# Two-sequence encoder: convolution branch, bidirectional gated linear attention, gated merge

A Trainium2 kernel in Tile, and a series of changes to it. Each change is traced through the code, then its result is given.

For each sequence, `projections` multiplies weight tiles with the activations held in `mv`; `fast` forms each pair of output tiles from seven block products, and there every fp32 operand is split into a high and a low F32R part. The convolution results, queries, keys, values, gates and decays go to DRAM tiles such as `ta_d`, `g_d`, `k_d` and `t_d`, and `mixers` reads them back, except the gates that `merge` takes, for `attention` and for the dense products that it interleaves with the heads. TensorE accumulates in three PSUM pools, ScalarE and VectorE evacuate and split, and the sync and scalar queues carry the loads and stores. SBUF tiles share slots by tag: 18 for `big`, 6 for `small`, 4 for `w` and 6 for `raw`. Generators such as `decays`, `gates` and `prepare` are stepped between the matmul groups, and Tile derives the semaphores from the order of the accesses in the code.

## The inputs

The reference program's inputs, by name, type and shape:

~~~text
x_prompt: float32 [1, 1024, 1024]
x_sample: float32 [1, 1024, 1024]
c_prompt: float32 [1, 1024]
c_sample: float32 [1, 1024]
w_ada: float32 [1, 1024, 3072]
b_ada: float32 [1, 3072]
norm_g: float32 [1, 1024]
w_in: float32 [1, 1024, 9248]
conv_w: float32 [1, 3, 1024]
conv_b: float32 [1, 1024]
w_gate_f: float32 [1, 16, 512]
b_gate_f: float32 [1, 512]
w_gate_b: float32 [1, 16, 512]
b_gate_b: float32 [1, 512]
gla_norm_g: float32 [1, 1024]
w_a_out: float32 [1, 1024, 1024]
w_b_out: float32 [1, 1024, 1024]
w_out: float32 [1, 1024, 1024]
final_norm_g: float32 [1024]
~~~

## The kernel

This version passes the check below. Parts that the changes do not touch are left out, as marked.

~~~python
from contextlib import ExitStack
from itertools import chain
import numpy as np
import concourse.bass as bass
import concourse.tile as tile
from concourse import mybir
from concourse.masks import make_identity
from concourse._compat import with_exitstack
F32 = mybir.dt.float32
F32R = mybir.dt.float32r
U8 = mybir.dt.uint8
AF = mybir.ActivationFunctionType
ALU = mybir.AluOpType
P = 128
D = 1024
KT = D // P
L = 1024
TB = L // P
HALF = 512
NH = 4
DV = 256
RANK = 16
EPS = 1e-6
LEVELS = (1, 2, 4, 8, 16, 32, 64)
MASKED = (1, 2, 4, 8, 16)
DEEP = 41.0
W_AB, W_AC, W_AX, W_AZ, W_Q, W_K, W_V, W_BZ, W_MA, W_MB, W_A, W_B, W_ADA, W_GATE = (
    0, 8, 16, 24, 32, 36, 40, 48, 56, 64, 72, 80, 88, 104)
NTILES = 112
NBIG, NSMALL, NW, NRAW = 18, 6, 4, 6
AHEAD = 4, 6
LENGTHS = (8, 5, 3, 2.5, 4, 2, 2)
LENGTH = 8 + 7 * 5 + 2 * 3 + 4 * 2.5 + 4 * 4 + 2 * 2 + 2 * 2
B11, B21, B22, B12 = "11", "21", "22", "12"
QUADRANTS = {B11: (0, 0), B12: (0, 1), B21: (1, 0), B22: (1, 1)}
V_C, V_NG, V_CB, V_GG, V_CW, V_BF, V_BB, V_ADA = 0, 16, 24, 32, 40, 64, 68, 72
NVEC = 96
def sub_ap(t, off, dims):
    a = t[:, :] if len(t.shape) == 2 else t[:, :, :]
    return bass.AP(a.tensor, a.offset + off, [list(a.ap[0])] + [list(x) for x in dims])
@with_exitstack
def encoder_kernel(ctx, tc, x_p, x_s, x_t, weights, w_lr, w_gate, w_out, vectors, b_gate, final_norm_g, masks, y_p, y_s):
# ... lines 43 to 46 left out
    const = ctx.enter_context(tc.tile_pool(name="const", bufs=1))
    sb = ctx.enter_context(tc.tile_pool(name="sb", bufs=1))
    psd = ctx.enter_context(tc.tile_pool(name="psd", bufs=4, space=bass.MemoryType.PSUM))
    psl = ctx.enter_context(tc.tile_pool(name="psl", bufs=2, space=bass.MemoryType.PSUM))
    psm = ctx.enter_context(tc.tile_pool(name="psm", bufs=2, space=bass.MemoryType.PSUM))
    dram = ctx.enter_context(tc.tile_pool(name="dram", bufs=1, space=bass.MemoryType.DRAM))
    def big(name, dtype=F32, shape=(P, 2, L)):
        return sb.tile(list(shape), dtype, name=name, tag="big", bufs=NBIG)
    def small(name, dtype=F32, shape=(P, L)):
        return sb.tile(list(shape), dtype, name=name, tag="small", bufs=NSMALL)
    def dense_ps():
        return psd.tile([P, HALF], F32, name="ps")
    def level_ps():
        return psl.tile([P, HALF], F32, name="pl")
    def misc_ps():
        return psm.tile([P, HALF], F32, name="pm")
    ident = const.tile([P, P], F32, name="ident")
    make_identity(nc, ident)
    vecs = const.tile([P, NVEC], F32, name="vecs")
    mod = const.tile([P, KT, 2, 2], F32, name="mod")
    s1 = const.tile([P, KT, 2], F32, name="s1")
    nbg = const.tile([P, 8], F32, name="nbg")
    consts = const.tile([P, 8], F32, name="consts")
    mhalf, eps = consts[:, :4], consts[:, 4:5]
    nc.vector.memset(mhalf, -0.5)
    nc.vector.memset(eps, EPS)
    ones = const.tile([P, P], F32R, name="ones")
    nc.vector.tensor_scalar(out=ones, in0=ident, scalar1=0.0, scalar2=1.0, op0=ALU.mult, op1=ALU.add)
    sc = const.tile([P, 2, KT], F32, name="sc")
    mk = const.tile([P, len(MASKED), P], U8, name="mk")
    q_d, k_d, v_d, z_d, t_d = ([dram.tile([NH, P, 2, L], F32, name=f"{n}_d{s}") for s in range(2)] for n in "qkvzt")
    kept_d = dram.tile([36, 7, P, 2 * HALF], F32, name="kept_d")
    g_d = [dram.tile([2 * KT, P, L], F32, name=f"g_d{s}") for s in range(2)]
    m1_d = [dram.tile([KT, P, L], F32, name=f"m1_d{s}") for s in range(2)]
    ta_d = [dram.tile([KT, P, L], F32, name=f"ta_d{s}") for s in range(2)]
    ob_d = [dram.tile([KT, P, L], F32, name=f"ob_d{s}") for s in range(2)]
    mg_d = [dram.tile([P, KT, L], F32, name=f"mg_d{s}") for s in range(2)]
    r1_d = dram.tile([P, L], F32, name="r1_d")
    wg_d = dram.tile([96, 2, NH * P], F32, name="wg_d")
    lr_d = [dram.tile([96, L], F32, name=f"lr_d{s}") for s in range(2)]
    gb_d = dram.tile([2, P, D], F32, name="gb_d")
    def staged(src, queue=lambda load: None):
        raw = sb.tile([P, HALF], F32, name="raw", tag="raw", bufs=NRAW)
        queue(nc.sync.dma_start(out=raw, in_=src))
        return raw
    def split(hi, lo, raw, engine):
        high = nc.scalar.copy(out=hi, in_=raw)
        engine.tensor_sub(out=lo, in0=raw, in1=hi.bitcast(F32))
        return high
    def load_w(i, w=None, **kw):
        with tc.high_priority(offset=30):
            parts = []
            raws = [staged(weights[i][:, half * HALF:(half + 1) * HALF], **kw) for half in range(2)]
            for half, raw in enumerate(raws):
                t = sb.tile([P, 2, 4, P], F32R, name="w", tag="w", bufs=NW) if w is None else w[:, half]
                split(t[:, 0], t[:, 1], raw.rearrange("p (k c) -> p k c", c=P), nc.vector)
                parts.append(t)
        return lambda k: (parts[k // 4][:, 0, k % 4, :], parts[k // 4][:, 1, k % 4, :])
    def product(out, terms, first=True, last=True):
        n = len(terms)
        for i, ((ahi, alo), (bhi, blo)) in enumerate(terms):
            nc.tensor.matmul(out, ahi, bhi, start=(first and i == 0), stop=False)
            nc.tensor.matmul(out, ahi, blo, start=False, stop=False)
            nc.tensor.matmul(out, alo, bhi, start=False, stop=(last and i == n - 1))
    def mm3(out, lhs, rhs, ks=range(KT), first=True, last=True):
        product(out, [(lhs(k), rhs(k)) for k in ks], first, last)
    class Moving:
        def __init__(self):
            self.hi, self.lo, self.th, self.tl = [None] * 4, [None] * 4, [None] * 4, [None] * 4
        def act(self, k, sl):
            return self.hi[k % 4][:, k // 4, sl], self.lo[k % 4][:, k // 4, sl]
        def operand(self, o, k):
            if o in QUADRANTS:
                kh, c = QUADRANTS[o]
                return self.act(k + 4 * kh, slice(c * HALF, (c + 1) * HALF))
            return self.th[k][:, o, :], self.tl[k][:, o, :]
        def sums(self, k, x):
            t = big("t", shape=(P, 4, HALF))
            b11, b12, b21, b22 = (x[:, r, c * HALF:(c + 1) * HALF] for r in range(2) for c in range(2))
            nc.vector.tensor_sub(out=t[:, 0, :], in0=b12, in1=b11)
# ... lines 127 to 130 left out
        def sum_parts(self, k, t):
            self.th[k], self.tl[k] = big("th", F32R, (P, 4, HALF)), big("tl", F32R, (P, 4, HALF))
            for o in range(0, 4, 2):
                split(self.th[k][:, o:o + 2, :], self.tl[k][:, o:o + 2, :], t[:, o:o + 2, :], nc.vector)
        def quadrant_parts(self, k, x):
            self.hi[k], self.lo[k] = big("hi", F32R), big("lo", F32R)
            for r in range(2):
                split(self.hi[k][:, r, :], self.lo[k][:, r, :], x[:, r, :], nc.vector)
    def stationary(load, keep=None):
        def new():
            return sb.tile([P, 2, 4 * P], F32R, name="w", tag="w", bufs=NW)
        def kept(t, n):
            if keep is not None:
                nc.sync.dma_start(out=kept_d[keep, n], in_=t.bitcast(F32).rearrange("p a c -> p (a c)"))
            return [t[:, 0, :], t[:, 1, :]]
        def parts(a, n):
            t = new()
            split(t[:, 0, :], t[:, 1, :], a, nc.vector)
            return kept(t, n)
# ... lines 150 to 154 left out
        x = sb.tile([P, 4 * P], F32, name="s1", tag="s1", bufs=1)
# ... lines 156 to 168 left out
    def loaded(keep):
        yield None
        for n in range(7):
            if n % 2:
                t = []
                for i in range(2):
                    x = sb.tile([P, 4 * P], F32R, name="wk", tag="raw", bufs=NRAW)
# ... lines 176 to 178 left out
            else:
                t = sb.tile([P, 2, 4 * P], F32R, name="w", tag="w", bufs=NW)
                nc.sync.dma_start(out=t.bitcast(F32).rearrange("p a c -> p (a c)"), in_=kept_d[keep, n])
                yield [t[:, 0, :], t[:, 1, :]]
    def fast(jobs, mv):
        P1, P5, P6, P2, P7, P4, P3 = range(7)
        moving = {P1: B11, P5: 0, P6: 1, P2: B21, P7: 2, P4: 3, P3: B22}
        steps = [(n - late, i) for n in range(len(jobs) + 1)
                 for i, late in ((P1, 0), (P5, 0), (P4, 1), (P6, 0), (P3, 1), (P2, 0), (P7, 0))
                 if 0 <= n - late < len(jobs)]
        ops = []
        def make():
            gens = [iter(())] * (len(jobs) + 1)
            def begin(n):
                if n < len(jobs):
                    gens[n] = jobs[n][0]()
                    next(gens[n])
            begin(0)
            for n, i in steps:
                if i == P6:
                    begin(n + 1)
                ops.append(next(gens[n]))
                yield
        maker = make()
        state = [{} for _ in jobs]
        for n, i in steps:
            load, place, there = jobs[n]
            while len(ops) < AHEAD[load.ready]:
                if next(maker, 0) == 0:
                    break
            job = state[n]
            first = i in (P1, P5, P2)
            if first:
                job[i] = level_ps() if i == P1 else dense_ps()
            ps = job[{P6: P1, P7: P1, P4: P1, P3: P5}.get(i, i)]
            whi, wlo = ops.pop(0)
            for k in range(4):
                (mhi, mlo), cs = mv.operand(moving[i], k), slice(k * P, (k + 1) * P)
                nc.tensor.matmul(ps, whi[:, cs], mhi, start=(first and k == 0), stop=False, skip_group_check=True)
                nc.tensor.matmul(ps, whi[:, cs], mlo, start=False, stop=False, skip_group_check=True)
                nc.tensor.matmul(ps, wlo[:, cs], mhi, start=False, stop=(k == 3), skip_group_check=True)
            if i in (P1, P6):
                job[i, "keep"] = sb.tile([P, HALF], F32, name="keep", tag="keep", bufs=3)
                nc.scalar.copy(out=job[i, "keep"], in_=ps)
            elif i == P5:
                if load.even:
                    nc.vector.tensor_copy(out=place(1, 1), in_=ps)
                else:
                    nc.scalar.copy(out=place(1, 1), in_=ps)
            elif i == P2:
                nc.vector.tensor_add(out=place(0, 0), in0=ps, in1=job[P1, "keep"])
                there(0, 0)
            elif i == P7:
                nc.vector.tensor_add(out=place(1, 1), in0=ps, in1=place(1, 1))
                there(1, 1)
            elif i == P4:
                nc.scalar.copy(out=place(1, 0), in_=ps)
                there(1, 0)
            elif i == P3:
                nc.vector.tensor_add(out=place(0, 1), in0=ps, in1=job[P6, "keep"])
                there(0, 1)
            yield
    def pair(i, j, place, there):
        done = [0, 0]
        def quarter(r, c):
            done[r] += 1
            if done[r] == 2:
                there(r)
        return Stationary(lambda n, kh: staged(weights[(i, j)[n]][:, kh * HALF:(kh + 1) * HALF])), place, quarter
    class Stationary:
        def __init__(self, load):
            self.load, self.keep, self.ready, self.even = load, None, False, False
        def __call__(self):
            return loaded(self.keep) if self.ready else stationary(self.load, self.keep)
    def value_tile(i, n, kh):
        raw = sb.tile([P, HALF], F32, name="raw", tag="raw", bufs=NRAW)
        nc.sync.dma_start(out=raw.rearrange("p (k c) -> p k c", c=P),
                          in_=weights[i + kh].rearrange("p (k c) -> p k c", c=2 * P)[:, :, n * P:(n + 1) * P])
        return raw
    def halves(i, use, act, w=None):
        w = w or load_w(i)
        for t in range(2):
            sl = slice(t * HALF, (t + 1) * HALF)
            ps = dense_ps()
            for ks in (range(KT // 2), range(KT // 2, KT)):
                mm3(ps, w, lambda k: act(k, sl), ks=ks, first=(ks[0] == 0), last=(ks[0] > 0))
                if ks[0]:
                    use(ps, sl)
                yield
    def group(items, act):
        ws = [load_w(i) for i, _ in items]
        pss = [[dense_ps(), dense_ps()] for _ in items]
        for k in range(KT):
            for w, ps in zip(ws, pss):
                for t in range(2):
                    mm3(ps[t], w, lambda k: act(k, slice(t * HALF, (t + 1) * HALF)), ks=[k], first=(k == 0), last=(k == KT - 1))
            yield
        for (_, use), ps in zip(items, pss):
            for t in range(2):
                use(ps[t], slice(t * HALF, (t + 1) * HALF))
    def run(steps):
        for _ in steps:
            pass
    def rms_scale(ss, n, width, name):
        r = sb.tile([P, n], F32, name=name, bufs=2)
        nc.gpsimd.tensor_scalar(out=r, in0=ss, scalar1=1.0 / width, scalar2=EPS,
                                op0=ALU.mult, op1=ALU.add)
        nc.gpsimd.tensor_tensor(out=r, in0=r, in1=mhalf[:, :n], op=ALU.pow)
        return r
    def over_features(parts, out, first=True, last=True):
        for i, x in enumerate(parts):
            for t in range(2):
                nc.tensor.matmul(out(t), ones if x.dtype == F32R else ones.bitcast(F32), x[:, t * HALF:(t + 1) * HALF],
                                 start=(first and i == 0), stop=(last and i == len(parts) - 1))
    def token_scale(sums, out, tmp):
        for t in range(2):
            y, m = out[:, t * HALF:(t + 1) * HALF], tmp[:, t * HALF:(t + 1) * HALF]
            nc.scalar.activation(out=y, in_=sums[t], func=AF.Abs_reciprocal_sqrt, scale=1.0 / D, bias=eps)
            nc.scalar.activation(out=m, in_=y, func=AF.Square, scale=1.0 / 32.0)
            nc.vector.scalar_tensor_tensor(out=m, in0=sums[t], scalar=D * EPS, in1=m, op0=ALU.add, op1=ALU.mult)
            nc.vector.scalar_tensor_tensor(out=y, in0=m, scalar=3.0, in1=y, op0=ALU.subtract, op1=ALU.mult)
    def scale(s, f, x, r):
        nc.vector.scalar_tensor_tensor(out=x, in0=x, scalar=s1[:, f, s:s + 1], in1=r, op0=ALU.mult, op1=ALU.mult)
    def shift(s, f, mv, x, sl):
        by = mod[:, f, 0, s:s + 1]
        hi, lo = mv.act(f, sl)
        nc.scalar.activation(out=hi, in_=x, func=AF.Identity, bias=by)
        nc.vector.scalar_tensor_tensor(out=lo, in0=x, scalar=by, in1=hi.bitcast(F32), op0=ALU.add, op1=ALU.subtract)
    order = []
    def after(later, sooner):
        tc.add_manual_dep(later.ins, sooner.ins.name, mybir.DependencyInfo(
            mybir.DependencyClass.NoSync, mybir.DependencyReason.DATA), reason="order")
    def queue(load):
        if order:
            after(load, order[-1])
        order.append(load)
    def ada(i):
        ps = misc_ps()
        for kg in range(2):
            raw = small("araw", shape=(P, 4, 2 * P))
            queue(nc.sync.dma_start(out=raw, in_=weights[i + kg].rearrange("p (k c) -> p k c", c=2 * P)))
            for k in range(4):
                nc.tensor.matmul(ps[:2, :2 * P], sc[:, :, 4 * kg + k], raw[:, k, :], start=(kg + k == 0), stop=(kg * k == 3))
        return ps[:2, :2 * P], raw[:2, 0, :]
    def start(mv):
        rows = small("rows", shape=(NVEC, P))
        queue(nc.sync.dma_start(out=rows, in_=vectors))
        vps = misc_ps()
        nc.tensor.transpose(out=vps[:, :NVEC], in_=rows, identity=ident[:NVEC, :NVEC])
        nc.vector.tensor_copy(out=vecs, in_=vps[:, :NVEC])
        nc.vector.tensor_scalar_mul(out=vecs[:, V_NG:V_NG + KT], in0=vecs[:, V_NG:V_NG + KT], scalar1=-0.5)
        nc.vector.tensor_scalar_mul(out=nbg, in0=vecs[:, V_BF:V_BF + 8], scalar1=-1.0 / 16.0)
        nc.scalar.activation(out=sc.rearrange("p s k -> p (s k)"), in_=vps[:, V_C:V_C + 16], func=AF.Sigmoid)
        nc.gpsimd.tensor_mul(out=sc.rearrange("p s k -> p (s k)"), in0=sc.rearrange("p s k -> p (s k)"),
                             in1=vecs[:, V_C:V_C + 16])
        nc.scalar.activation(out=consts[:, 5:6], in_=sc[:, 0, :1], func=AF.Abs_reciprocal_sqrt, bias=eps)
        xT = [big("xT") for _ in range(KT // 2)]
        sums = [level_ps(), level_ps()]
        def tokens(i):
            sq = big("sq")
            for b in range(2):
                queue(nc.sync.dma_start(out=xT[i][:, b, :], in_=x_t[0, i + 4 * b]))
                nc.scalar.activation(out=sq[:, b, :], in_=xT[i][:, b, :], func=AF.Square)
            last = i == KT // 2 - 1
            if not last:
                nc.vector.tensor_add(out=sq[:, 0, :], in0=sq[:, 0, :], in1=sq[:, 1, :])
            over_features([sq[:, b, :] for b in range(1 + last)], lambda t: sums[t], i == 0, last)
        def feature(f):
            ps, mrow = ada(W_ADA + 2 * f)
            yield
            nc.vector.tensor_copy(out=mrow, in_=ps)
            tp = misc_ps()
            for j in range(2):
                nc.tensor.matmul(tp[:, 2 * j:2 * j + 2], mrow[:, j * P:(j + 1) * P], ident[:2, :2], start=True, stop=True)
            nc.vector.tensor_tensor(out=mod[:, f], in0=tp[:, :4].rearrange("p (j s) -> p j s", s=2),
                                    in1=sub_ap(vecs, V_ADA + f, [[KT, 2], [0, 2]]), op=ALU.add)
            nc.vector.tensor_scalar(out=s1[:, f, :], in0=mod[:, f, 1, :], scalar1=1.0,
                                    scalar2=vecs[:, V_NG + f:V_NG + f + 1], op0=ALU.add, op1=ALU.mult)
            yield
        first = []
        def products(f, t):
            sl = slice(t * HALF, (t + 1) * HALF)
            for w, ps in zip(first, banks):
                mm3(ps[t], w, lambda k: mv.act(k, sl), ks=[f], first=(f == 0), last=(f == KT - 1))
        def weights_of(i):
            first.append(load_w((W_AC, W_AX, W_AZ)[i], w=big("wf", F32R, (P, 2, 2, 4, P)) if i == 2 else None, queue=queue))
        features = chain(*[feature(f) for f in range(KT)])
        next(features)
        tokens(0)
        tokens(1)
        next(features)
        tokens(2)
        tokens(3)
        weights_of(0)
        rr = small("rr")
        token_scale(sums, rr, small("tmp"))
        weights_of(1)
        next(features)
        weights_of(2)
        banks = [[dense_ps(), dense_ps()], [dense_ps(), dense_ps()], [level_ps(), level_ps()]]
# ... lines 379 to 395 left out
        def sums_of(k):
            for b in range(2):
                nc.scalar.activation(out=xT[k][:, b, :], in_=xT[k][:, b, :], func=AF.Identity,
                                     bias=mod[:, k + 4 * b, 0, 0:1])
            mv.sum_parts(k, mv.sums(k, xT[k]))
        return [[(b[t], slice(t * HALF, (t + 1) * HALF)) for t in range(2)] for b in banks], sums_of
    def gate_rows():
        acc = big("gacc")
        for k in range(KT):
            for t in range(2):
                sl = slice(t * HALF, (t + 1) * HALF)
                raw = staged(weights[W_GATE + k][:, sl])
                for seq in range(2):
                    out, by = acc[:, seq, sl], sc[:, seq, k:k + 1]
                    if k == 0:
                        nc.vector.tensor_scalar_mul(out=out, in0=raw, scalar1=by)
                    else:
                        nc.vector.scalar_tensor_tensor(out=out, in0=raw, scalar=by, in1=out, op0=ALU.mult, op1=ALU.add)
            yield
        bias = small("bias")
        nc.sync.dma_start(out=bias, in_=b_gate.broadcast_to([P, D]))
        yield
        for seq in range(2):
            parts = big("gp", F32R)
            split(parts[:, 0, :], parts[:, 1, :], acc[:, seq, :], nc.vector)
            sums = [misc_ps(), misc_ps()]
            over_features((parts[:, 0, :], parts[:, 1, :]), lambda t: sums[t])
            for t in range(2):
                sl = slice(t * HALF, (t + 1) * HALF)
                nc.vector.tensor_add(out=acc[:, seq, sl], in0=sums[t], in1=bias[:, sl])
            nc.scalar.dma_start(out=gb_d[seq], in_=acc[:, seq, :])
            yield
    def prepare():
        acc = small("acc")
        for i in range(KT):
            for t in range(2):
                sl = slice(t * HALF, (t + 1) * HALF)
                x = staged(x_t[1, i][:, sl])
                nc.scalar.activation(out=x if i else acc[:, sl], in_=x, func=AF.Square)
                if i:
                    nc.vector.tensor_add(out=acc[:, sl], in0=acc[:, sl], in1=x)
            yield
        parts = small("sqh", F32R), small("sql", F32R)
        split(parts[0], parts[1], acc, nc.vector)
        sums = [misc_ps(), misc_ps()]
        over_features(parts, lambda t: sums[t])
        token_scale(sums, acc, small("tmp"))
        nc.scalar.dma_start(out=r1_d, in_=acc)
        yield
    def refill(mv, src, scaled):
        rr = None
        if scaled:
            rr = small("rr")
            nc.sync.dma_start(out=rr, in_=r1_d)
        def load(k):
            x = big("x")
            nc.sync.dma_start(out=x, in_=src[k::4].rearrange("b p t -> p b t"))
            return x
        def prepared(k, x):
            if scaled:
                for b in range(2):
                    scale(1, k + 4 * b, x[:, b, :], rr)
                    nc.scalar.activation(out=x[:, b, :], in_=x[:, b, :], func=AF.Identity,
                                         bias=mod[:, k + 4 * b, 0, 1:2])
            return mv.sums(k, x)
        if not scaled:
            for k in range(4):
                x = load(k)
# ... lines 464 to 471 left out
            yield
            mv.quadrant_parts(k, x)
            yield
            mv.sum_parts(k, t)
            yield
    def projections(s, mv, started):
        def tile_of(kind):
            made = {}
            def place(r, c):
                sl = slice(c * HALF, (c + 1) * HALF)
                if kind == "big":
                    if "t" not in made:
                        made["t"] = big("pair")
                    return made["t"][:, r, sl]
                if r not in made:
                    made[r] = small("single")
                return made[r][:, sl]
            return place
        whole = slice(0, L)
        def taps(ct, pr):
            w = [vecs[:, V_CW + 8 * i + ct:V_CW + 8 * i + ct + 1] for i in range(3)]
            u = small("u")
            nc.scalar.activation(out=u, in_=pr, func=AF.Identity, scale=w[1], bias=vecs[:, V_CB + ct:V_CB + ct + 1])
            for i, src, dst in ((0, slice(0, L - 1), slice(1, L)), (2, slice(1, L), slice(0, L - 1))):
                nc.vector.scalar_tensor_tensor(out=u[:, dst], in0=pr[:, src], scalar=w[i], in1=u[:, dst],
                                               op0=ALU.mult, op1=ALU.add)
            return u
        def row(place, r):
            a = place(r, 0)
            return bass.AP(a.tensor, a.offset, [list(a.ap[0]), [1, L]])
        def silu(z, sg):
            nc.scalar.activation(out=sg, in_=z, func=AF.Sigmoid)
            nc.vector.tensor_mul(out=z, in0=z, in1=sg)
        def conv_jobs(ct):
            pc, px, pz, pb = tile_of("big"), tile_of("big"), tile_of("small"), tile_of("small")
            us = {}
            def x_there(r):
                nc.vector.tensor_mul(out=row(pc, r), in0=row(pc, r), in1=row(px, r))
                us[r] = taps(ct + r, row(pc, r))
            def z_there(r):
                silu(row(pz, r), row(px, r))
                nc.vector.tensor_mul(out=us[r], in0=us[r], in1=row(pz, r))
            def b_there(r):
                nc.vector.tensor_mul(out=us[r], in0=us[r], in1=row(pb, r))
                nc.scalar.dma_start(out=ta_d[s][ct + r], in_=us[r])
            return [pair(w + ct, w + ct + 1, p, there) for w, p, there in (
                (W_AC, pc, lambda r: None), (W_AX, px, x_there), (W_AZ, pz, z_there), (W_AB, pb, b_there))]
        def last_conv_jobs(ct):
            p1, p2 = tile_of("big"), tile_of("big")
            u, done = [], []
            def cx_there(r):
                done.append(r)
                if len(done) == 2:
                    nc.vector.tensor_mul(out=row(p1, 0), in0=row(p1, 0), in1=row(p1, 1))
                    u.append(taps(ct, row(p1, 0)))
            def zb(r):
                done.append(r)
                if r == 0:
                    silu(row(p2, 0), row(p1, 1))
                    nc.vector.tensor_mul(out=u[0], in0=u[0], in1=row(p2, 0))
                if len(done) == 4:
                    nc.vector.tensor_mul(out=u[0], in0=u[0], in1=row(p2, 1))
                    nc.scalar.dma_start(out=ta_d[s][ct], in_=u[0])
            return [pair(W_AC + ct, W_AX + ct, p1, cx_there), pair(W_AZ + ct, W_AB + ct, p2, zb)]
        def out_job(i, dst, gate=None):
            p = tile_of("small")
            def there(r):
                if gate == "silu":
                    silu(row(p, r), small("sg"))
                elif gate:
                    nc.scalar.activation(out=row(p, r), in_=row(p, r), func=AF.Sigmoid)
                nc.scalar.dma_start(out=dst[r], in_=row(p, r))
            load, place, quarter = pair(i, i + 1, p, there)
            if W_V <= i < W_BZ:
                load.load = lambda n, kh: value_tile(i, n, kh)
            return load, place, quarter
        jobs = []
        if started:
            first_conv(s, mv, started, taps, silu)
        for ct in range(1, 7, 2):
            jobs += conv_jobs(ct)
        jobs += last_conv_jobs(KT - 1)
        n_conv = len(jobs)
        for w, d in ((W_Q, q_d), (W_K, k_d)):
            jobs.append(out_job(w, [d[s][r, :, 0, :] for r in range(2)]))
        for g in range(NH):
            jobs.append(out_job(W_V + 2 * g, [v_d[s][g, :, r, :] for r in range(2)]))
            jobs.append(out_job(W_BZ + 2 * g, [z_d[s][g, :, r, :] for r in range(2)], "silu"))
        for f in range(0, KT, 2):
            jobs.append(out_job(W_MA + f, [g_d[s][f + r] for r in range(2)], "sigmoid"))
        for n, (load, _, _) in enumerate(jobs):
            load.keep, load.ready, load.even = n, s == 1, n >= n_conv
        if not started:
            run(low_ranks(s, mv))
            more = last_conv_jobs(0)
            jobs = more + jobs
            n_conv += len(more)
        steps = 7 * (len(jobs) - n_conv)
        side = chain(decays(s), gate_rows() if s else ())
        n_side = (1 + 8 * NH) + (KT + 1 + 2 if s else 0)
        owed = 0.0
        for n, _ in enumerate(fast(jobs, mv)):
            if n + 1 >= 7 * n_conv:
                owed += 1.02 * n_side / steps
                while owed >= 1.0:
                    owed -= 1.0
                    next(side, None)
        run(side)
    def first_conv(s, mv, started, taps, silu):
        banks, sums_of = started
        pr, zs = small("pr"), [small("z") for _ in range(2)]
        z, sg = zs
        for ps, sl in banks[0]:
            nc.scalar.copy(out=pr[:, sl], in_=ps)
        for ps, sl in banks[1]:
            nc.vector.tensor_mul(out=pr[:, sl], in0=ps, in1=pr[:, sl])
        for ps, sl in banks[2]:
            nc.scalar.copy(out=z[:, sl], in_=ps)
        pb = small("pb")
        more = chain(halves(W_AB, lambda ps, sl: nc.scalar.copy(out=pb[:, sl], in_=ps), mv.act), low_ranks(s, mv))
        next(more)
        for k in range(4):
            sums_of(k)
            next(more, None)
        run(more)
        u = taps(0, pr)
        silu(z, sg)
        nc.vector.tensor_mul(out=u, in0=u, in1=z)
        nc.vector.tensor_mul(out=u, in0=u, in1=pb)
        nc.scalar.dma_start(out=ta_d[s][0], in_=u)
        mf = small("mf", shape=(P, len(MASKED), P))
        nc.sync.dma_start(out=mf, in_=masks)
        nc.vector.tensor_copy(out=mk, in_=mf)
    def mixers(s, mv):
        def gates():
            for w, d in ((W_Q, q_d), (W_K, k_d)):
                for h in range(2, NH):
                    sg = small("sg")
                    yield from halves(w + h, lambda ps, sl: nc.scalar.copy(out=sg[:, sl], in_=ps), mv.act)
                    nc.scalar.dma_start(out=d[s][h, :, 0, :], in_=sg)
            def gate(i):
                sg = small("sg")
                def use(ps, sl):
                    nc.scalar.activation(out=sg[:, sl], in_=ps, func=AF.Sigmoid)
                    if sl.stop == L:
                        nc.scalar.dma_start(out=g_d[s][i], in_=sg)
                return use
            n = 2 * KT - 2
            for i in range(KT, n):
                yield from halves(W_MA + i, gate(i), mv.act)
            yield from group([(W_MA + i, gate(i)) for i in range(n, n + 2)], mv.act)
        def first_out():
            act = reload(ta_d[s])
            def gated(f):
                g = small("g")
                nc.sync.dma_start(out=g, in_=g_d[s][f])
                def use(ps, sl):
                    nc.vector.tensor_mul(out=g[:, sl], in0=ps, in1=g[:, sl])
                    if sl.stop == L:
                        nc.scalar.dma_start(out=m1_d[s][f], in_=g)
                return use
            yield from group([(W_A + f, gated(f)) for f in range(2)], act)
            scales = prepare() if s == 0 else iter(())
            for f in range(2, KT - 2):
                for _ in halves(W_A + f, gated(f), act):
                    next(scales, None)
                    yield
            run(scales)
            yield from group([(W_A + f, gated(f)) for f in range(KT - 2, KT)], act)
        dense, each = chain(gates(), first_out()), (2 * KT + 4) * 4.0 / NH
        owed = 0.0
        for h in range(NH):
            for length in attention(s, h):
                owed += each * length / LENGTH
                while owed >= 1.0:
                    owed -= 1.0
                    next(dense, None)
        run(dense)
    def low_ranks(s, mv):
        raw = small("raw_lr", shape=(P, KT, 2 * RANK))
        nc.sync.dma_start(out=raw, in_=w_lr)
        w = sb.tile([P, KT, 4 * RANK], F32R, name="wlr", tag="w", bufs=NW)
        split(w[:, :, :2 * RANK], w[:, :, 2 * RANK:], raw, nc.vector)
        yield
        lr, lrs = small("lr", shape=(2 * RANK, L)), small("lrs", F32R, (96, L))
        for t in range(2):
            sl = slice(t * HALF, (t + 1) * HALF)
            ps = dense_ps()
            for k in range(KT):
                for i, h in enumerate(mv.act(k, sl)):
                    nc.tensor.matmul(ps[:4 * RANK], w[:, k, :], h, start=(k + i == 0), stop=(k * i == KT - 1))
            nc.scalar.copy(out=lr[:, sl], in_=ps[2 * RANK:4 * RANK])
            nc.vector.tensor_add(out=lr[:, sl], in0=ps[:2 * RANK], in1=lr[:, sl])
            nc.scalar.copy(out=lrs[:32, sl], in_=lr[:, sl])
            nc.vector.tensor_sub(out=lrs[32:64, sl], in0=lr[:, sl], in1=lrs.bitcast(F32)[:32, sl])
            nc.scalar.copy(out=lrs[64:96, sl], in_=lr[:, sl])
            yield
        nc.scalar.dma_start(out=lr_d[s], in_=lrs.bitcast(F32))
    def decays(s):
        if s == 0:
            wgs = small("wgs", F32R, (96, 2, NH * P))
            tmp = big("tmp", shape=(P, 2, 2, NH * P))
            wraw = tmp[:96, 0]
            nc.sync.dma_start(out=wraw, in_=w_gate)
            nc.vector.tensor_copy(out=wgs, in_=wraw)
            nc.vector.tensor_sub(out=wraw[64:96], in0=wraw[64:96], in1=wgs.bitcast(F32)[64:96])
            nc.vector.tensor_copy(out=wgs[64:96], in_=wraw[64:96])
            nc.scalar.dma_start(out=wg_d, in_=wgs.bitcast(F32))
        yield
        for h in range(NH):
            wg, lrs = small("wg", F32R, (96, 2, P)), small("lrs", F32R, (96, L))
            nc.sync.dma_start(out=wg.bitcast(F32), in_=wg_d[:, :, h * P:(h + 1) * P])
            nc.sync.dma_start(out=lrs.bitcast(F32), in_=lr_d[s])
            yield
            t1, t2 = big("t1"), big("t2")
            for slot, d in ((1, 0), (0, 1)):
                i = 4 * d + h
                for t in range(2):
                    sl = slice(t * HALF, (t + 1) * HALF)
                    z = misc_ps()
                    nc.tensor.matmul(z, wg[:, d, :], lrs[:, sl], start=True, stop=True)
                    nc.scalar.activation(out=t1[:, slot, sl], in_=z, func=AF.Abs, bias=vecs[:, V_BF + i:V_BF + i + 1])
                    nc.scalar.activation(out=t2[:, slot, sl], in_=z, func=AF.Relu, scale=-1.0 / 16.0, bias=nbg[:, i:i + 1])
                yield
            nc.scalar.activation(out=t1, in_=t1, func=AF.Exp, scale=-1.0)
            yield
            nc.scalar.activation(out=t1, in_=t1, func=AF.Ln, bias=1.0)
            nc.vector.scalar_tensor_tensor(out=t2, in0=t1, scalar=1.0 / 16.0, in1=t2, op0=ALU.mult, op1=ALU.add)
            yield
            nc.scalar.activation(out=t1, in_=t2, func=AF.Exp, scale=-1.0)
            for slot in range(2):
                t3 = small("t3")
                nc.vector.tensor_scalar_max(out=t3, in0=t1[:, slot, :], scalar1=float(np.exp(-DEEP)))
                yield
                nc.scalar.activation(out=t3, in_=t3, func=AF.Ln)
                nc.vector.scalar_tensor_tensor(out=t3, in0=t2[:, slot, :], scalar=DEEP, in1=t3, op0=ALU.min, op1=ALU.add)
                nc.vector.scalar_tensor_tensor(out=t1[:, slot, :], in0=t3, scalar=1.0, in1=t1[:, slot, :],
                                               op0=ALU.subtract, op1=ALU.mult, reverse0=True)
            nc.scalar.dma_start(out=t_d[s][h], in_=t1)
            yield
    def attention(s, h):
        n_own, n_level, n_keys, n_states, n_out, n_scale, n_turn = LENGTHS
        T, qk = big("T"), big("qk")
        nc.sync.dma_start(out=T, in_=t_d[s][h])
        qs, kr = qk[:, 0, :], qk[:, 1, :]
        nc.sync.dma_start(out=qs, in_=q_d[s][h, :, 0, :])
        nc.sync.dma_start(out=kr, in_=k_d[s][h, :, 0, :])
        nc.scalar.mul(out=qs, in_=qs, mul=float(P) ** -0.5)
        Q, K = big("Q"), big("K")
        AT = small("AT", shape=(P, TB, P))
        nc.vector.tensor_mul(out=Q, in0=T, in1=qs.unsqueeze(1).broadcast_to([P, 2, L]))
        def level_products(km, qm):
            for g in range(2):
                pl = level_ps()
                for j in range(4):
                    c = 4 * g + j
                    nc.tensor.matmul(pl[:, j * P:(j + 1) * P], km[:, c * P:(c + 1) * P], qm(c), start=True, stop=True)
                yield slice(4 * g, 4 * g + 4), pl.rearrange("p (c t) -> p c t", t=P)
        nc.vector.tensor_mul(out=K[:, 0, :], in0=qs, in1=kr)
# ... lines 731 to 733 left out
        X = big("Xh", F32R), big("Xl", F32R)
        split(*X, K, nc.vector)
        nc.scalar.copy(out=K[:, 0, :], in_=kr)
        nc.vector.tensor_copy(out=K[:, 1, :], in_=kr)
        yield n_own
        def own_products(j):
            pls = [level_ps(), level_ps()]
            over_features([x[:, j, :] for x in X], lambda t: pls[t])
            for g in range(2):
                yield slice(4 * g, 4 * g + 4), pls[g].rearrange("p (c t) -> p c t", t=P)
        for cs, pl in own_products(0):
            nc.scalar.copy(out=AT[:, cs, :], in_=pl)
        for i, B in enumerate(LEVELS):
            n = L // (2 * B)
            if B == 1:
# ... lines 749 to 773 left out
        V = big("Vh", F32R, (P, TB, DV)), big("Vl", F32R, (P, TB, DV))
# ... lines 775 to 782 left out
        Td = sb.tile([P, 2, TB], F32, name="Td", bufs=2)
# ... lines 784 to 822 left out
        SB = big("SBh", F32R, (P, TB, DV)), big("SBl", F32R, (P, TB, DV))
        for _ in states(1, lambda c: (SB[0][:, c, :], SB[1][:, c, :])):
            yield n_states
        SF = big("SF", F32R, (P, 4, 2, DV))
        forward = states(0, lambda c: (SF[:, c % 4, 0, :], SF[:, c % 4, 1, :]))
        for c in range(TB):
# ... lines 829 to 831 left out
            if c % 4 == 0:
                ot = small("ot", shape=(P, 4, DV))
                ss = sb.tile([P, 4], F32, name="oss", bufs=2)
# ... lines 835 to 853 left out
            for j in range(2):
# ... lines 855 to 860 left out
                if half:
                    nc.scalar.dma_start(out=ob_d[s][i], in_=sz[:, j, :])
    def reload(src, tiles=None, ks=range(KT)):
        tiles = [None] * KT if tiles is None else tiles
        for k in ks:
            b = big("b", F32R)
            for t in range(2):
                sl = slice(t * HALF, (t + 1) * HALF)
                split(b[:, 0, sl], b[:, 1, sl], staged(src[k][:, sl]), nc.vector)
            tiles[k] = b
        return lambda k, sl: (tiles[k][:, 0, sl], tiles[k][:, 1, sl])
    def merge(s, fill):
        early, late = range(KT - 2), range(KT - 2, KT)
        tiles = [None] * KT
        act = reload(ob_d[s], tiles, early)
        def gated(f):
            g, m1 = small("g"), small("m1")
            nc.sync.dma_start(out=g, in_=g_d[s][KT + f])
            nc.sync.dma_start(out=m1, in_=m1_d[s][f])
            def use(ps, sl):
                nc.vector.tensor_mul(out=g[:, sl], in0=ps, in1=g[:, sl])
                nc.vector.tensor_add(out=g[:, sl], in0=m1[:, sl], in1=g[:, sl])
            return g, use
# ... lines 884 to 900 left out
    def final(mv):
# ... lines 902 to 906 left out
        for s in range(2):
            for tb in range(TB):
                ts = slice(tb * P, (tb + 1) * P)
                mg = big("mg", F32R, (P, 2, KT, P))
                for ks in (slice(0, 4), slice(4, KT)):
                    raw = sb.tile([P, HALF], F32, name="raw", tag="raw", bufs=NRAW).rearrange("p (k t) -> p k t", t=P)
# ... lines 913 to 919 left out
                ss = sb.tile([P, 4], F32, name="ss", bufs=2)
# ... lines 921 to 931 left out
                r = sb.tile([P, 1], F32, name="rs", bufs=2)
# ... lines 933 to 953 left out
_OUTS = [((1, L, D), "float32"), ((1, L, D), "float32")]
def _masks():
    i = np.arange(P)
    out = np.zeros((P, len(MASKED), P), np.float32)
    for n, b in enumerate(MASKED):
        blk = i // b
        out[:, n, :] = (blk[:, None] // 2 == blk[None, :] // 2) & (blk[:, None] != blk[None, :])
    return out
# ... lines 962 to 964 left out
    def tiles(w, k=KT):
        nk, nc = D // (k * P), w.shape[1] * k // D
        return w.reshape(nk, k, P, nc, D // k).transpose(3, 0, 2, 1, 4).reshape(nk * nc, P, D)
# ... lines 968 to 985 left out
def kernel(**inputs):
# ... lines 987 to 990 left out
    for name, a in _layout(**inputs).items():
        a = np.ascontiguousarray(a)
        arrays[f"in_{name}_dram"] = a
        args.append(nc.dram_tensor(f"in_{name}_dram", a.shape, mybir.dt.from_np(a.dtype), kind="ExternalInput").ap())
    for i, (shape, dtype) in enumerate(_OUTS):
        dt = mybir.dt.from_np(np.dtype(dtype))
        args.append(nc.dram_tensor(f"out_{i}_dram", shape, dt, kind="ExternalOutput").ap())
# ... lines 998 to 1002 left out
~~~

## The check

Each version is built for the chip and then run in the instruction-level simulator with its race detector on. The run must end, and the outputs must be finite and agree with the reference within bounds. A version can fail by a data race (a PSUM bank conflict among them), a semaphore race, a deadlock, NaN or inf, wrong values, a read of memory that it has not written, or a refusal by the build. The simulator fills memory that was never written with NaN and refuses most reads of bytes that still belong to an earlier tile. Tile gives a tile its slot at its first write; tiles of one tag take their slots in the order in which the code first writes them, while other ready work may be reordered; a deadlock over slots is found when the kernel is built.

## Change 1, to the kernel above

~~~diff
--- before.py
+++ after.py
@@ -82,7 +82,6 @@
     ob_d = [dram.tile([KT, P, L], F32, name=f"ob_d{s}") for s in range(2)]
     mg_d = [dram.tile([P, KT, L], F32, name=f"mg_d{s}") for s in range(2)]
     r1_d = dram.tile([P, L], F32, name="r1_d")
-    wg_d = dram.tile([96, 2, NH * P], F32, name="wg_d")
     lr_d = [dram.tile([96, L], F32, name=f"lr_d{s}") for s in range(2)]
     gb_d = dram.tile([2, P, D], F32, name="gb_d")
     def staged(src, queue=lambda load: None):
@@ -475,7 +474,7 @@
             mv.sum_parts(k, t)
             yield
     def projections(s, mv, started):
-        def tile_of(kind):
+        def tile_of(kind, r=None):
             made = {}
             def place(r, c):
                 sl = slice(c * HALF, (c + 1) * HALF)
@@ -483,9 +482,10 @@
                     if "t" not in made:
                         made["t"] = big("pair")
                     return made["t"][:, r, sl]
-                if r not in made:
-                    made[r] = small("single")
-                return made[r][:, sl]
+                for i in range(2):
+                    if i not in made:
+                        made[i] = small("single")
+                return made[i if r is None else r][:, sl]
             return place
         whole = slice(0, L)
         def taps(ct, pr):
@@ -568,7 +568,7 @@
             n_conv += len(more)
         steps = 7 * (len(jobs) - n_conv)
         side = chain(decays(s), gate_rows() if s else ())
-        n_side = (1 + 8 * NH) + (KT + 1 + 2 if s else 0)
+        n_side = (1 + 6 * NH) + (KT + 1 + 2 if s else 0)
         owed = 0.0
         for n, _ in enumerate(fast(jobs, mv)):
             if n + 1 >= 7 * n_conv:
@@ -668,28 +668,25 @@
             yield
         nc.scalar.dma_start(out=lr_d[s], in_=lrs.bitcast(F32))
     def decays(s):
-        if s == 0:
-            wgs = small("wgs", F32R, (96, 2, NH * P))
-            tmp = big("tmp", shape=(P, 2, 2, NH * P))
-            wraw = tmp[:96, 0]
-            nc.sync.dma_start(out=wraw, in_=w_gate)
-            nc.vector.tensor_copy(out=wgs, in_=wraw)
-            nc.vector.tensor_sub(out=wraw[64:96], in0=wraw[64:96], in1=wgs.bitcast(F32)[64:96])
-            nc.vector.tensor_copy(out=wgs[64:96], in_=wraw[64:96])
-            nc.scalar.dma_start(out=wg_d, in_=wgs.bitcast(F32))
+        wgs = small("wgs", F32R, (96, 2, NH * P))
+        lrs = small("lrs", F32R, (96, L))
+        tmp = big("tmp", shape=(P, 2, 2, NH * P))
+        wraw = tmp[:96, 0]
+        nc.sync.dma_start(out=lrs.bitcast(F32), in_=lr_d[s])
+        nc.sync.dma_start(out=wraw, in_=w_gate)
+        nc.vector.tensor_copy(out=wgs, in_=wraw)
+        nc.vector.tensor_sub(out=wraw[64:96], in0=wraw[64:96], in1=wgs.bitcast(F32)[64:96])
+        nc.vector.tensor_copy(out=wgs[64:96], in_=wraw[64:96])
         yield
         for h in range(NH):
-            wg, lrs = small("wg", F32R, (96, 2, P)), small("lrs", F32R, (96, L))
-            nc.sync.dma_start(out=wg.bitcast(F32), in_=wg_d[:, :, h * P:(h + 1) * P])
-            nc.sync.dma_start(out=lrs.bitcast(F32), in_=lr_d[s])
-            yield
             t1, t2 = big("t1"), big("t2")
+            t3 = [small("t3") for _ in range(2)]
             for slot, d in ((1, 0), (0, 1)):
                 i = 4 * d + h
                 for t in range(2):
                     sl = slice(t * HALF, (t + 1) * HALF)
                     z = misc_ps()
-                    nc.tensor.matmul(z, wg[:, d, :], lrs[:, sl], start=True, stop=True)
+                    nc.tensor.matmul(z, wgs[:, d, h * P:(h + 1) * P], lrs[:, sl], start=True, stop=True)
                     nc.scalar.activation(out=t1[:, slot, sl], in_=z, func=AF.Abs, bias=vecs[:, V_BF + i:V_BF + i + 1])
                     nc.scalar.activation(out=t2[:, slot, sl], in_=z, func=AF.Relu, scale=-1.0 / 16.0, bias=nbg[:, i:i + 1])
                 yield
~~~

The change keeps `wgs` and `lrs` in SBUF for all heads of `decays` instead of reloading them per head, drops `wg_d`, and creates both `single` tiles at the first `place` call. Two things are to be checked: whether the `small` slots suffice for `single`, `sg` and `t3` while `wgs` and `lrs` stay held, and whether `place` still returns the row asked for, with unwritten tiles taking no slot.

`wgs` and `lrs` live through all heads: two of the six `small` slots. `fast` writes row 1 of job n at P5, before both rows of job n−1 end at P4 and P3, so three `single` tiles can be live, and `silu` adds one `sg`: 2 + 3 + 1 = 6. A `t3` can be live across its `yield` as well. Its remaining work, the `Ln` and two `scalar_tensor_tensor` calls, uses `t1`, `t2` and `t3` alone and asks for no `small` slot, so it ends without `sg`, and a waiting `sg` gets its slot.

Inside `place`, `r` is its own parameter and hides `r=None` of `tile_of`. Callers pass 0 or 1, so `made[r]` is returned. The first call makes both tiles, but each takes a slot at its first write: row 1 at P5, row 0 at P2. The list `t3 = [small("t3") for _ in range(2)]` is never written, since the inner `t3 = small("t3")` rebinds the name.

`wgs[:, d, h * P:(h + 1) * P]` selects the columns that the `wg_d` load fetched.

Verdict: it passes the check.

Result: the version passed the check.

## Change 2, on top of change 1

~~~diff
--- before.py
+++ after.py
@@ -474,7 +474,7 @@
             mv.sum_parts(k, t)
             yield
     def projections(s, mv, started):
-        def tile_of(kind, r=None):
+        def tile_of(kind):
             made = {}
             def place(r, c):
                 sl = slice(c * HALF, (c + 1) * HALF)
@@ -697,12 +697,13 @@
             yield
             nc.scalar.activation(out=t1, in_=t2, func=AF.Exp, scale=-1.0)
             for slot in range(2):
-                t3 = small("t3")
-                nc.vector.tensor_scalar_max(out=t3, in0=t1[:, slot, :], scalar1=float(np.exp(-DEEP)))
-                yield
-                nc.scalar.activation(out=t3, in_=t3, func=AF.Ln)
-                nc.vector.scalar_tensor_tensor(out=t3, in0=t2[:, slot, :], scalar=DEEP, in1=t3, op0=ALU.min, op1=ALU.add)
-                nc.vector.scalar_tensor_tensor(out=t1[:, slot, :], in0=t3, scalar=1.0, in1=t1[:, slot, :],
+                nc.vector.tensor_scalar_max(out=t3[slot], in0=t1[:, slot, :], scalar1=float(np.exp(-DEEP)))
+            yield
+            for slot in range(2):
+                nc.scalar.activation(out=t3[slot], in_=t3[slot], func=AF.Ln)
+                nc.vector.scalar_tensor_tensor(out=t3[slot], in0=t2[:, slot, :], scalar=DEEP, in1=t3[slot],
+                                               op0=ALU.min, op1=ALU.add)
+                nc.vector.scalar_tensor_tensor(out=t1[:, slot, :], in0=t3[slot], scalar=1.0, in1=t1[:, slot, :],
                                                op0=ALU.subtract, op1=ALU.mult, reverse0=True)
             nc.scalar.dma_start(out=t_d[s][h], in_=t1)
             yield
~~~

The change uses the two `t3` tiles made at the start of each head, computing both clamps before one `yield` and finishing both slots after it, and drops the unused parameter of `tile_of`. Two things are to be checked: whether `wgs`, `lrs` and both `t3` tiles leave the `small` slots free of a circular wait with `single` and `sg`, and whether each `t3[slot]` reads `t1` before it is overwritten.

`wgs` and `lrs` hold two of the six `small` slots through all heads. Between P5 of job n and P4 of job n−1, three `single` tiles are live. If `t3[0]` comes next there, it is the sixth tile. `t3[1]` then waits for `t3[0]`, whose `Ln` and two `scalar_tensor_tensor` calls need only `t1`, `t2` and itself; the last writes `t1[:, 0, :]`, while the clamp of `t3[1]` reads `t1[:, 1, :]`. So `t3[0]` ends without `t3[1]`.

When `sg` or a `single` comes next, both `t3` tiles can be live, yet neither needs a further `small` slot to end. What can stay is two tiles of `decays` and three `single` tiles, and `sg` is the sixth. No circle closes.

Both clamps stand before the `yield`, and each reads its own `t1[:, slot, :]`. The only later write of that slice is the last `scalar_tensor_tensor`, which takes `t3[slot]` as `in0` and therefore follows the clamp through the `Ln`. The store to `t_d` comes after both slots. The parameter dropped from `tile_of` was hidden by `place`'s own `r`.

Verdict: it passes the check.

Result: the version passed the check.

## Change 3, on top of change 1

~~~diff
--- before.py
+++ after.py
@@ -82,6 +82,7 @@
     ob_d = [dram.tile([KT, P, L], F32, name=f"ob_d{s}") for s in range(2)]
     mg_d = [dram.tile([P, KT, L], F32, name=f"mg_d{s}") for s in range(2)]
     r1_d = dram.tile([P, L], F32, name="r1_d")
+    wg_d = dram.tile([96, 2, NH * P], F32, name="wg_d")
     lr_d = [dram.tile([96, L], F32, name=f"lr_d{s}") for s in range(2)]
     gb_d = dram.tile([2, P, D], F32, name="gb_d")
     def staged(src, queue=lambda load: None):
@@ -474,7 +475,7 @@
             mv.sum_parts(k, t)
             yield
     def projections(s, mv, started):
-        def tile_of(kind, r=None):
+        def tile_of(kind):
             made = {}
             def place(r, c):
                 sl = slice(c * HALF, (c + 1) * HALF)
@@ -482,10 +483,9 @@
                     if "t" not in made:
                         made["t"] = big("pair")
                     return made["t"][:, r, sl]
-                for i in range(2):
-                    if i not in made:
-                        made[i] = small("single")
-                return made[i if r is None else r][:, sl]
+                if r not in made:
+                    made[r] = small("single")
+                return made[r][:, sl]
             return place
         whole = slice(0, L)
         def taps(ct, pr):
@@ -568,7 +568,7 @@
             n_conv += len(more)
         steps = 7 * (len(jobs) - n_conv)
         side = chain(decays(s), gate_rows() if s else ())
-        n_side = (1 + 6 * NH) + (KT + 1 + 2 if s else 0)
+        n_side = (1 + 8 * NH) + (KT + 1 + 2 if s else 0)
         owed = 0.0
         for n, _ in enumerate(fast(jobs, mv)):
             if n + 1 >= 7 * n_conv:
@@ -679,33 +679,30 @@
         nc.vector.tensor_copy(out=wgs[64:96], in_=wraw[64:96])
         yield
         for h in range(NH):
-            t1, t2 = big("t1"), big("t2")
-            t3 = [small("t3") for _ in range(2)]
             for slot, d in ((1, 0), (0, 1)):
                 i = 4 * d + h
+                t12, t3 = big("t12"), small("t3")
+                t1, t2 = t12[:, 0, :], t12[:, 1, :]
                 for t in range(2):
                     sl = slice(t * HALF, (t + 1) * HALF)
                     z = misc_ps()
                     nc.tensor.matmul(z, wgs[:, d, h * P:(h + 1) * P], lrs[:, sl], start=True, stop=True)
-                    nc.scalar.activation(out=t1[:, slot, sl], in_=z, func=AF.Abs, bias=vecs[:, V_BF + i:V_BF + i + 1])
-                    nc.scalar.activation(out=t2[:, slot, sl], in_=z, func=AF.Relu, scale=-1.0 / 16.0, bias=nbg[:, i:i + 1])
+                    nc.scalar.activation(out=t1[:, sl], in_=z, func=AF.Abs, bias=vecs[:, V_BF + i:V_BF + i + 1])
+                    nc.scalar.activation(out=t2[:, sl], in_=z, func=AF.Relu, scale=-1.0 / 16.0, bias=nbg[:, i:i + 1])
                 yield
-            nc.scalar.activation(out=t1, in_=t1, func=AF.Exp, scale=-1.0)
-            yield
-            nc.scalar.activation(out=t1, in_=t1, func=AF.Ln, bias=1.0)
-            nc.vector.scalar_tensor_tensor(out=t2, in0=t1, scalar=1.0 / 16.0, in1=t2, op0=ALU.mult, op1=ALU.add)
-            yield
-            nc.scalar.activation(out=t1, in_=t2, func=AF.Exp, scale=-1.0)
-            for slot in range(2):
-                t3 = small("t3")
-                nc.vector.tensor_scalar_max(out=t3, in0=t1[:, slot, :], scalar1=float(np.exp(-DEEP)))
+                nc.scalar.activation(out=t1, in_=t1, func=AF.Exp, scale=-1.0)
+                nc.scalar.activation(out=t1, in_=t1, func=AF.Ln, bias=1.0)
+                nc.vector.scalar_tensor_tensor(out=t2, in0=t1, scalar=1.0 / 16.0, in1=t2, op0=ALU.mult, op1=ALU.add)
                 yield
+                nc.scalar.activation(out=t1, in_=t2, func=AF.Exp, scale=-1.0)
+                nc.vector.tensor_scalar_max(out=t3, in0=t1, scalar1=float(np.exp(-DEEP)))
                 nc.scalar.activation(out=t3, in_=t3, func=AF.Ln)
-                nc.vector.scalar_tensor_tensor(out=t3, in0=t2[:, slot, :], scalar=DEEP, in1=t3, op0=ALU.min, op1=ALU.add)
-                nc.vector.scalar_tensor_tensor(out=t1[:, slot, :], in0=t3, scalar=1.0, in1=t1[:, slot, :],
+                yield
+                nc.vector.scalar_tensor_tensor(out=t3, in0=t2, scalar=DEEP, in1=t3, op0=ALU.min, op1=ALU.add)
+                nc.vector.scalar_tensor_tensor(out=t1, in0=t3, scalar=1.0, in1=t1,
                                                op0=ALU.subtract, op1=ALU.mult, reverse0=True)
-            nc.scalar.dma_start(out=t_d[s][h], in_=t1)
-            yield
+                nc.scalar.dma_start(out=t_d[s][h, :, slot, :], in_=t1)
+                yield
     def attention(s, h):
         n_own, n_level, n_keys, n_states, n_out, n_scale, n_turn = LENGTHS
         T, qk = big("T"), big("qk")
~~~

The change restores the earlier `tile_of`, declares `wg_d` again, and makes `decays` process one direction at a time in a shared `t12` tile, storing each slot of `t_d` separately. Two things are to be checked: whether both slots of `t_d` hold their own direction's result before `attention` loads `T`, and whether `t3`, `wgs` and `lrs` share the `small` slots with `single` and `sg` without a circular wait.

Each pass of `for slot, d in ((1, 0), (0, 1))` takes a fresh `t12`, forms `z` from `wgs[:, d, h * P:(h + 1) * P]`, uses the biases of `i = 4 * d + h`, and ends in `nc.scalar.dma_start(out=t_d[s][h, :, slot, :], in_=t1)`. Slot 1 thus gets direction 0 and slot 0 direction 1. `t1` and `t2` are the separate rows 0 and 1 of `t12`. Four heads give eight stores of [P, L], and `run(side)` drains `decays` before `projections` returns. The load `nc.sync.dma_start(out=T, in_=t_d[s][h])` in `attention` covers both slots, so Tile orders it after both stores.

`wgs` and `lrs` hold two of six `small` slots to the last head. Three `single` tiles can be live between P5 of a job and P4 of the one before, and `sg` is the sixth. `t3` takes its slot at `tensor_scalar_max` and crosses one `yield`. Only two `scalar_tensor_tensor` calls on `t1`, `t2` and `t3` remain, and they need no `small` slot. `t3` therefore ends without `sg` or `single`, and no circle closes. The redeclared `wg_d` is not accessed.

Verdict: it passes the check.

Result: the version passed the check.
